# A change to a kernel

A Trainium2 kernel in Tile. Each change is traced through the code before it is run; then its result is given, and at the end why.

## The inputs

From the reference program:

~~~python
D_MODEL = 1024
BATCH = 1
SEQ = 256
DEPTH = 2
CHUNK = 64
D_A = 512
CONV_A_WIDTH = 31
D_B = 512
POOL_WINDOWS = (2, 4, 8, 16)
POOL_GROUPS = len(POOL_WINDOWS)
POOL_GROUP_DIM = D_B // POOL_GROUPS
D_MIX_EVEN = D_A + D_B
IN_EVEN = 2 * D_A + D_B
D_C = 512
CONV_C_WIDTH = 3
D_D = 512
SGU_BLOCK = 128
SGU_HEADS = 4
SGU_HEAD_DIM = D_D // SGU_HEADS
D_MIX_ODD = D_C + D_D
IN_ODD = 3 * D_C + 2 * D_D
D_FF_DENSE = 2816
N_EXPERTS = 8
TOP_K = 2
D_FF_EXPERT = 3584
ALPHA = (2 * DEPTH) ** 0.25
BETA = (8 * DEPTH) ** -0.25
LN_EPS = 1e-5
N_EVEN = (DEPTH + 1) // 2
N_ODD = DEPTH // 2
kernel_name = "hybrid_conv_pool_shortconv_sgu_moe_deepnorm"
~~~

The reference program's inputs, by name, type and shape:

~~~text
x: float32 [1, 256, 1024]
even_w_in: float32 [1, 1024, 1536]
even_conv_a_w: float32 [1, 31, 512]
even_conv_a_b: float32 [1, 512]
even_norm_a_g: float32 [1, 512]
even_norm_a_b: float32 [1, 512]
even_pool_w: float32 [1, 4, 128, 128]
even_pool_scale: float32 [1, 512]
even_w_out: float32 [1, 1024, 1024]
even_ln1_g: float32 [1, 1024]
even_ln1_b: float32 [1, 1024]
even_ffn_w_gate: float32 [1, 1024, 2816]
even_ffn_w_up: float32 [1, 1024, 2816]
even_ffn_w_down: float32 [1, 2816, 1024]
even_ln2_g: float32 [1, 1024]
even_ln2_b: float32 [1, 1024]
odd_w_in: float32 [1, 1024, 2560]
odd_conv_c_w: float32 [1, 3, 512]
odd_sgu_norm_g: float32 [1, 512]
odd_sgu_norm_b: float32 [1, 512]
odd_sgu_w: float32 [1, 4, 128, 128]
odd_sgu_b: float32 [1, 4, 128]
odd_w_out: float32 [1, 1024, 1024]
odd_ln1_g: float32 [1, 1024]
odd_ln1_b: float32 [1, 1024]
odd_router: float32 [1, 1024, 8]
odd_moe_w_gate: float32 [1, 8, 1024, 3584]
odd_moe_w_up: float32 [1, 8, 1024, 3584]
odd_moe_w_down: float32 [1, 8, 3584, 1024]
odd_ln2_g: float32 [1, 1024]
odd_ln2_b: float32 [1, 1024]
~~~

## The kernel

This version passes the check below. Parts that the changes do not touch are left out, as marked.

~~~python
from collections import deque
from contextlib import ExitStack
import concourse.bass as bass
import concourse.tile as tile
from concourse import mybir
from concourse._compat import with_exitstack
F32 = mybir.dt.float32
F32R = mybir.dt.float32r
I32 = mybir.dt.int32
U32 = mybir.dt.uint32
AF = mybir.ActivationFunctionType
OP = mybir.AluOpType
AX = mybir.AxisListType
PSUM = bass.MemoryType.PSUM
P = 128
T = 256
D = 1024
DB = D // P
FF = 2816
FE = 3584
NE = 8
ALPHA = 4.0 ** 0.25
EPS = 1e-5
WIN_TAPS = 31
E_TAPS = 6
LNS = ("even_ln1", "even_ln2", "odd_ln1")
RSQRT_SEED = 0x5F3759DF
HI_BUFS, LO_BUFS = 6, 5
LOOK_HI, LOOK_LO = 4, 3
# ... lines 30 to 36 stand in the diff
AHEAD = {"ft": (0, 50), "fd": (20, 24), "fa": (2, 17), "fc": (3, 48), "fe": (7, 50), "fb": (8, 56), "f0": (9, 16), "f1": (10, 60)}
IN_HI, IN_LO = (15, 16, 17), (18, 19)
TAIL, TAIL_HI, TAIL_LO = 12, 2, 1
RANK_AT = 1
FILL = (5, 2, 5, 4)
PUMPS = (9, 9, 10, 6, 10)
PLAIN_B, PLAIN_Y = 0, 1
HOLD_EARLY, HOLD_FF = 1, 9
CUT_FF, CUT_GATE = 3, 6
FIRST_CUT = 1
WARM = (6, 0, 0)
FAST1, HI1, LO1 = True, 5, 4
ZL = (1, 3)
TURN_AT = (6, 6)
CAPS = (64, 160, 128, 128, 64, 64, 64, 64)
STARTS = ((0, 0), (2, 2), (1, 6), (6, 4), (4, 6), (5, 8), (3, 10), (7, 12))
FBLOCKS = ((0, 1024), (1024, 1024), (2048, 1024), (3072, 512))
class Halves:
    def __init__(self, tiles):
        self.tiles = tiles
    def __getitem__(self, at):
        p, k, f = at
        if isinstance(k, int):
            return self.tiles[k // 4][p, k % 4, f]
        q = k.start // 4
        return self.tiles[q][p, k.start - 4 * q:k.stop - 4 * q, f]
@with_exitstack
def tile_trunk(ctx: ExitStack, tc: tile.TileContext, a: dict, out: bass.AP, caps=CAPS, starts=STARTS,
               stop=None, dump=None):
    nc = tc.nc
    te, ve, se, pe_, sy = nc.tensor, nc.vector, nc.scalar, nc.gpsimd, nc.sync
    ctx.enter_context(tc.manual_schedule())
    consts = ctx.enter_context(tc.tile_pool(name="consts", bufs=1))
    rawp = ctx.enter_context(tc.tile_pool(name="rawp", bufs=RAW_BUFS))
    hip = ctx.enter_context(tc.tile_pool(name="hip", bufs=HI_BUFS))
    lop = ctx.enter_context(tc.tile_pool(name="lop", bufs=LO_BUFS))
    tok = ctx.enter_context(tc.tile_pool(name="tok", bufs=1))
    small = ctx.enter_context(tc.tile_pool(name="small", bufs=4))
    early = ExitStack()
    fx = ctx.enter_context(tc.tile_pool(name="fx", bufs=1, side="right"))
    big = early.enter_context(tc.tile_pool(name="big", bufs=1))
    lnp = early.enter_context(tc.tile_pool(name="lnp", bufs=1))
    psum = ctx.enter_context(tc.tile_pool(name="psum", bufs=4, space=PSUM))
    def bank(tag="mm"):
        return psum.tile([P, 512], F32, name=tag, tag=tag)
    def mm(o, lhsT, rhs, start, stop):
        te.matmul(o, lhsT, rhs, start=start, stop=stop)
    chunks, slot_pools = [], {"ra": rawp}
    raws, his, los, ahead = {}, {}, {}, {}
    state = {"use": 0}
    def cols_chunk(w, c0):
        chunks.append((lambda: w[:, c0:c0 + 256].rearrange("(k p) f -> p k f", p=P), DB, 256))
    def rows_chunk(w, r0):
        chunks.append((lambda: w[r0:r0 + 256, :].rearrange("(k p) f -> p k f", p=P), 2, D))
    def block_chunk(w, r0, c0):
        chunks.append((lambda: w[r0:r0 + 512, c0:c0 + 512].rearrange("(k p) f -> p k f", p=P), 4, 512))
    def raw_half(n):
        c, h = divmod(n, 2)
        src, k, f = chunks[c]
        if c in ahead and ahead[c] in ("whi", "wlo"):
            if c not in raws:
                pool = hip if ahead[c] == "whi" else lop
                raws[c] = [pool.tile([P, k // 2, f], F32, name=ahead[c]) for _ in range(2)]
                for i, r in enumerate(raws[c]):
                    sy.dma_start(r, src()[:, i * k // 2:(i + 1) * k // 2, :])
            return raws[c][h]
        if c not in raws:
            tag = ahead.get(c, "raw")
            raws[c] = slot_pools[tag[:2]].tile([P, k, f], F32, name="raw", tag=tag)
            v = src()
            if c < FIRST_CUT:
                for i in range(2):
                    sy.dma_start(raws[c][:, :, i * P:(i + 1) * P], v[:, :, i * P:(i + 1) * P])
            elif c < len(chunks) - LAST_CUT:
                sy.dma_start(raws[c], v)
            else:
                for i in range(2):
                    sy.dma_start(raws[c][:, i * k // 2:(i + 1) * k // 2, :], v[:, i * k // 2:(i + 1) * k // 2, :])
        return raws[c][:, :, h * P:(h + 1) * P] if k == DB else raws[c][:, h * k // 2:(h + 1) * k // 2, :]
    spare = []
    made = {"hi": 0, "lo": 0}
    plain = set()
    def prep(hi_to, lo_to):
        hi_to, lo_to = (min(v, 2 * len(chunks) - 1) for v in (hi_to, lo_to))
        while made["hi"] <= hi_to:
            n = made["hi"]
            made["hi"] += 1
            r = raw_half(n)
            if n not in his and n not in plain:
                his[n] = hip.tile(list(r.shape), F32R, name="whi")
                se.activation(his[n], r, AF.Copy)
        while made["lo"] <= lo_to:
            n = made["lo"]
            made["lo"] += 1
            if n not in los and n not in plain:
                r = raw_half(n)
                los[n] = lop.tile(list(r.shape), F32R, name="wlo")
                ve.tensor_tensor(los[n], r, his[n].bitcast(F32), op=OP.subtract)
    def spare_half():
        if not spare:
            two = rawp.tile([P, 2, D], F32R, name="held", tag="raw")
            spare.extend((two[:, 0, :], two[:, 1, :]))
        return spare.pop(0)
    def hold(n):
        r = raw_half(n)
        for d in (his, los):
            if n not in d:
                d[n] = spare_half().rearrange("p (k f) -> p k f", k=r.shape[1])
                if d is his:
                    se.activation(his[n], r, AF.Copy)
                else:
                    ve.tensor_tensor(los[n], r, his[n].bitcast(F32), op=OP.subtract)
    def use(count=1):
        n = state["use"]
        state["use"] = n + count
        if count == 1:
            end = n > 2 * len(chunks) - TAIL
            prep(n + (TAIL_HI if end else LOOK_HI), n + (TAIL_LO if end else LOOK_LO))
# ... lines 155 to 157 left out
    def use_plain():
        n = state["use"]
        state["use"] = n + 1
        prep(n + LOOK_HI, n + LOOK_LO)
        return raw_half(n)
# ... lines 163 to 165 left out
    mg, mu, md = a["odd_moe_w_gate"][0], a["odd_moe_w_up"][0], a["odd_moe_w_down"][0]
# ... lines 167 to 194 left out
    for c in range(max(c1 for _, c1 in AHEAD.values())):
        if c in IN_HI + IN_LO:
            continue
        tag = min((v[0], t) for t, v in held_by.items() if t == "raw" or AHEAD[t][0] <= c < AHEAD[t][1])[1]
# ... lines 199 to 203 left out
    for n, g in enumerate(passes):
# ... lines 205 to 221 left out
    def expert(p, w, r0, nr, c0, ncol):
        def src():
            if p and p not in eid_reg:
                eid_reg[p] = sy.value_load(ctli[0:1, p:p + 1], min_val=0, max_val=NE - 1)
            if p == 0:
                v = w[0, r0:r0 + nr, c0:c0 + ncol]
            else:
                v = w[bass.ds(eid_reg[p], 1), r0:r0 + nr, c0:c0 + ncol].rearrange("o r f -> (o r) f")
            return v.rearrange("(k p) f -> p k f", p=P)
        chunks.append((src, nr // P, ncol))
    for what, p, f in plan:
        f0, nf = FBLOCKS[f]
        for h in range(nf // 256):
            if not any(n == P for _, n in _blocks(caps[p])):
                plain.update((2 * len(chunks), 2 * len(chunks) + 1))
            if what == "d":
                expert(p, md, f0 + h * 256, 256, 0, D)
            else:
                rows = D * 256 // nf
                expert(p, mg if what == "g" else mu, h * rows, rows, f0, nf)
# ... lines 242 to 244 left out
    def stay_warm(n, w, m=None):
        m = w[:, 0:512] if m is None else m
        b = bank("acc") if n else None
        for _ in range(n):
            mm(b[:, :m.shape[1]], w[:, 0:P], m, True, True)
    ev = ctx.enter_context(ExitStack())
    evp = ev.enter_context(tc.tile_pool(name="evp", bufs=1))
# ... lines 252 to 259 left out
    X = tok.tile([P, 2, D], F32, name="tok")
    for t in range(2):
        sy.dma_start(X[:, t, :], x_in[t * P:(t + 1) * P, :])
    ones = consts.tile([P, P], F32)
    ve.memset(ones, 1.0)
    ident = consts.tile([P, P], F32)
    ve.memset(ident, 1.0)
    pe_.affine_select(ident, ident, pattern=[[1, P]], compare_op=OP.is_equal, fill=0.0, base=0,
# ... lines 268 to 270 left out
    pe_.affine_select(upper, ones, pattern=[[1, P]], compare_op=OP.is_gt, fill=0.0, base=0,
                      channel_multiplier=-1)
    def bcast(src, n):
        return bass.AP(tensor=src.tensor, offset=src.offset, ap=[[0, P], [1, n]])
    def row_bcast(pool, src, n, name, tag=None):
        t = pool.tile([P, n], F32, name=name, tag=tag or name)
        pe_.dma_start(t, bcast(src, n))
# ... lines 278 to 284 left out
    def load_vecs():
        b = bank()
        te.transpose(b[:, 0:28], vrow, ident[:28, :28])
        te.transpose(b[:, 128:252], crow, ident[:124, :124])
        se.activation(vecs, b[:, 0:28], AF.Copy)
        se.activation(convw, b[:, 128:252], AF.Copy)
    def load_gains():
        b = bank("acc")
        te.transpose(b[:, 0:48], lrow, ident[:48, :48])
        se.activation(lnv, b[:, 0:48], AF.Copy)
    def split_T(src, dst, t):
        for q in range(2):
            b = bank()
            for k in range(4):
                te.transpose(b[:, k * P:(k + 1) * P], src[:, (4 * q + k) * P:(4 * q + k + 1) * P], ident)
# ... lines 300 to 302 left out
    def gained_T(dst, t, q, ln):
        bs = [bank("acc" if t else "mm") for _ in range(2)]
        for k in range(4):
            c = 4 * q + k
            o = bs[k // 2][:, k % 2 * P:(k % 2 + 1) * P]
            if t in quick:
                mm(o, X[:, t, c * P:(c + 1) * P], quick[t][0], True, True)
            else:
                te.transpose(o, X[:, t, c * P:(c + 1) * P], ident)
        for k in range(4):
            c = 4 * q + k
            o = bs[k // 2][:, k % 2 * P:(k % 2 + 1) * P]
            g, b = (lnv[:, 16 * LNS.index(ln) + i + c:][:, :1] for i in (0, 8))
            if k < 2:
                se.activation(dst[:, k, :], o, AF.Identity, scale=g, bias=b)
            else:
                ve.tensor_scalar(dst[:, k, :], o, g, b, op0=OP.mult, op1=OP.add)
    def turn_split(dst, ln):
        cs = {}
        def turn(t, q, part):
            h = dst[:, 4 * q:4 * q + 4, t * P:(t + 1) * P]
            if part == 0:
                cs[t, q] = evac[0][:, 512 * q:512 * (q + 1)].rearrange("p (k f) -> p k f", k=4)
                gained_T(cs[t, q], t, q, ln)
                se.activation(h, cs[t, q], AF.Copy)
# ... lines 328 to 331 left out
    def ws_tile(w, xT, b=None, t=None):
        wh, wl = w
        if b is None:
            b = bank()
# ... lines 336 to 338 left out
        for k in range(DB):
# ... lines 340 to 342 left out
            if k < DB - 1:
                mm(o, wh[:, k, :], x_, k == 0, False)
                mm(ol, wl[:, k, :], xl, False, False)
            else:
                mm(ol, wl[:, k, :], xl, False, False)
                mm(o, wh[:, k, :], x_, False, True)
        return b
    evac = []
    def combine(b, o=None):
        c = evac[0][:, 1024 + T * (evac[1] % 2):][:, 0:T]
        se.activation(c, b[:, T:], AF.Copy)
# ... lines 354 to 356 left out
        ve.tensor_tensor(o, b[:, :T], c, op=OP.add)
        return o
    def wm(o, lh, ll, wh, wl, start, stop):
        mm(o, lh, wh, start, False)
        mm(o, ll, wh, False, False)
        mm(o, lh, wl, False, stop)
    def split(dst_hi, dst_lo, y, scale=None):
        if scale is None:
            se.activation(dst_hi, y, AF.Copy)
            ve.tensor_tensor(dst_lo, y, dst_hi.bitcast(F32), op=OP.subtract)
        else:
            se.activation(dst_hi, y, AF.Copy, scale=scale)
            ve.scalar_tensor_tensor(dst_lo, y, scale, dst_hi.bitcast(F32), op0=OP.mult, op1=OP.subtract)
    def rstd_of(v):
        n = v.shape[1]
        def new(name):
            return small.tile([P, n], F32, name=f"{name}{n}", bufs=4 if n == 1 else 2)
        def times(y, h):
            u = new("ln_u")
            if n == 1:
                ve.tensor_scalar(u, y, y, h, op0=OP.mult, op1=OP.mult)
            else:
                ve.tensor_tensor(u, y, y, op=OP.mult)
                ve.tensor_tensor(u, u, h, op=OP.mult)
            return u
        e, y = new("ln_v"), new("ln_y")
        ve.tensor_scalar(e, v, EPS, None, op0=OP.add)
        ve.tensor_scalar(y.bitcast(I32), e.bitcast(I32), -0.5, float(RSQRT_SEED), op0=OP.mult, op1=OP.add)
        h = [new("ln_h") for _ in range(2)]
        for a_, f in zip(h, (-0.5, -1.6875)):
            ve.tensor_scalar(a_, e, f, None, op0=OP.mult)
        u, t, z, r = times(y, h[0]), new("ln_t"), new("ln_z"), new("ln_y")
        ve.scalar_tensor_tensor(t, u, 5.0 / 3.0, u, op0=OP.add, op1=OP.mult)
        ve.scalar_tensor_tensor(z, t, 1.25, y, op0=OP.add, op1=OP.mult)
        ve.scalar_tensor_tensor(r, times(z, h[1]), 2.25, z, op0=OP.add, op1=OP.mult)
        return r
    def aggregate(st):
        mv = small.tile([P, 2], F32, name="ln_mv", bufs=2)
        ve.bn_aggr(mv, st)
        return mv
    def half(h):
        return slice(h * 512, (h + 1) * 512)
    def stats(parts):
        st = small.tile([P, len(parts), 6], F32, name="ln_st")
        for i, s in enumerate(parts):
            ve.bn_stats(st[:, i, :], s)
        return aggregate(st)
    def residual(xres, acc, t, h, st):
        s = slice(h * 512, (h + 1) * 512)
        ve.scalar_tensor_tensor(xres[:, t, s], xres[:, t, s], ALPHA, acc, op0=OP.mult, op1=OP.add)
        ve.bn_stats(st[:, h, :], xres[:, t, s])
    quick = {}
    def unit(t, st, fast):
        r = X[:, t, :]
        quick.pop(t, None)
        mv = aggregate(st)
        off = small.tile([P, 1], F32, name="ln_off", bufs=2)
        if fast:
            ve.tensor_scalar(off, mv[:, 0:1], -1.0, None, op0=OP.mult)
            for h in range(2):
                s = slice(h * 512, (h + 1) * 512)
                se.activation(r[:, s], r[:, s], AF.Identity, bias=off)
            rs = rstd_of(mv[:, 1:2])
            diag = lnp.tile([P, P], F32, name="rstds", bufs=2)
            ve.tensor_scalar(diag, ident, rs, None, op0=OP.mult)
            quick[t] = diag, rs
            return
        rs = rstd_of(mv[:, 1:2])
        ve.tensor_scalar(off, mv[:, 0:1], rs, -1.0, op0=OP.mult, op1=OP.mult)
        for h in range(2):
            s = slice(h * 512, (h + 1) * 512)
            se.activation(r[:, s], r[:, s], AF.Identity, scale=rs, bias=off)
    def level(t):
        if t in quick:
            for h in range(2):
                r = X[:, t, half(h)]
                se.activation(r, r, AF.Copy, scale=quick[t][1])
    def affine(gb, t, h):
        r = X[:, t, half(h)]
        ve.tensor_tensor(r, r, gb[0][:, half(h)], op=OP.mult)
        ve.tensor_tensor(r, r, gb[1][:, half(h)], op=OP.add)
    def gains(which, rows):
        for i, w in enumerate(("_g", "_b")):
            pe_.dma_start(rows[:, i, :], bcast(a[which + w][0], D))
        return rows[:, 0, :], rows[:, 1, :]
    def residual_ln(acc, lhs, ws, which, turn, nxt, more, last=False):
        sts = [small.tile([P, 2, 6], F32, name="ln_st") for _ in range(2)]
# ... lines 444 to 446 left out
        def rows(t, upto):
            while left[t] and len(left[t]) > 2 * len(ws) - upto:
                h, i = left[t].pop(0)
                s = half(h)
                lh, ll = lhs(i, t)
                wm(acc[t][h], lh, ll, ws[i][0][:, 0, s], ws[i][1][:, 0, s], False, i == len(ws) - 1)
        rows(0, 8)
        rows(1, 8 if last else TURN_AT[0])
        for h in range(2):
            residual(X, acc[0][h], 0, h, sts[0])
        unit(0, sts[0], not last)
        residual(X, acc[1][0], 1, 0, sts[1])
        if last:
            residual(X, acc[1][1], 1, 1, sts[1])
# ... lines 461 to 465 left out
        if not last:
            residual(X, acc[1][1], 1, 1, sts[1])
        turn(0, 1, 1)
        at = state["use"]
        prep(state["use"] + (more if last or not FAST1 else HI1), made["lo"] - 1)
        unit(1, sts[1], FAST1 and not last)
        prep(state["use"] + more, state["use"] + (0 if last else more - 1 if not FAST1 else LO1))
# ... lines 473 to 489 left out
    def out_proj(yT, hook=None, plain_y=None):
        acc = [[bank("acc") for _ in range(2)] for _ in range(2)]
# ... lines 492 to 494 left out
        for i in range(4):
            w = use() if plain_y is None else use_plain()
            for t in range(2):
                if plain_y is None:
                    lh, ll = lhs(i, t)
                for h in range(2):
                    s = slice(h * 512, (h + 1) * 512)
                    if plain_y is not None:
                        mm(acc[t][h], plain_y[:, i, t * P:(t + 1) * P], w[:, 0, s], i == 0, False)
                        continue
                    wm(acc[t][h], lh, ll, w[0][:, 0, s], w[1][:, 0, s], i == 0, False)
            if hook is not None:
                hook(i)
        return acc, lambda i, t: lhs(4 + i, t), use(4)
    raw_half(0)
    raw_half(2)
    sy.dma_start(crow, a["even_conv_a_w"][0].rearrange("k (j p) -> (k j) p", p=P))
    for i, n in enumerate(names):
        sy.dma_start(vrow[4 * i:4 * i + 4, :], a[n][0].rearrange("(j p) -> j p", p=P))
    sy.dma_start(vrow[16:28, :], a["odd_conv_c_w"][0].rearrange("k (j p) -> (k j) p", p=P))
    m0 = evp.tile([P, 4, T], F32, name="m0")
    m1 = evp.tile([P, 4, P], F32, name="m1")
    ramp = evp.tile([P, 4, 16], F32, name="ramp", tag="prod", bufs=3)
# ... lines 518 to 524 left out
    xT = big.tile([P, DB, 2 * T], F32R, name="big")
    for t in range(2):
        split_T(X[:, t, :], xT, t)
# ... lines 528 to 530 left out
    sy.dma_start(gw, a["even_pool_w"][0].rearrange("g c d -> c g d"))
    for i, n in enumerate(n + w for n in LNS for w in ("_g", "_b")):
        sy.dma_start(lrow[8 * i:8 * i + 8, :], a[n][0].rearrange("(j p) -> j p", p=P))
# ... lines 534 to 563 left out
    held = [fx.tile([P, n, P], F32, name="diag", tag=tag) for n, tag in ((16, "ft"), (4 * E_TAPS - 16, "fd"))]
# ... lines 565 to 603 left out
    bs = [bank("acc") for _ in range(2)]
# ... lines 605 to 622 left out
    bs = [bank("acc") for _ in range(2)]
# ... lines 624 to 630 left out
    bs = [bank("acc") for _ in range(2)]
# ... lines 632 to 643 left out
    def conv_norm(i):
# ... lines 645 to 648 left out
        bs = []
# ... lines 650 to 653 left out
        mv = small.tile([P, 2, 2], F32, name="ln_mv2", bufs=1)
        for t, b in enumerate(bs):
            st = small.tile([P, 1, 6], F32, name="ln_st1", bufs=2)
            ve.bn_stats(st[:, 0, :], b)
            ve.bn_aggr(mv[:, t, :], st)
        rs = rstd_of(mv[:, :, 1])
# ... lines 660 to 664 left out
    def conv_out(q):
# ... lines 666 to 670 left out
        for jj in range(2):
            j = 2 * q + jj
            s = evp.tile([P, T], F32, name="prod", bufs=3)
            se.activation(s, b[:, jj * T:(jj + 1) * T], AF.Silu, scale=vec("even_norm_a_g", j),
                          bias=vec("even_norm_a_b", j))
# ... lines 676 to 712 left out
        ve.tensor_tensor(s, s, sg, op=OP.mult)
# ... lines 714 to 723 left out
    acc, lhs, ws = out_proj(yT, hook, yb if PLAIN_Y else None)
    ev.close()
    fe = ctx.enter_context(tc.tile_pool(name="fe", bufs=1, side="right"))
    evac.append(fe.tile([P, 2048], F32, name="evac", tag="fe"))
# ... lines 728 to 736 left out
    acc = [[bank("acc") for _ in range(2)] for _ in range(2)]
# ... lines 738 to 755 left out
    fy = ctx.enter_context(tc.tile_pool(name="fy", bufs=1, side="right"))
# ... lines 757 to 759 left out
    fc = fy.tile([P, 4, 512], F32, name="fc")
# ... lines 761 to 783 left out
    def gate_norm(t):
        mv = stats([vd[:, t, :]])
        rs = rstd_of(mv[:, 1:2])
# ... lines 787 to 789 left out
    residual_ln(acc, ff_lhs, ws, "even_ln2", turn_split(x2T, "even_ln2"), gate_rows, 4 + 3)
    evac[0] = fx.tile([P, 2048], F32, name="evac2", tag="fd")
    gb = gains("even_ln2", fe.tile([P, 2, D], F32, name="rows2", tag="fe"))
    if dumped("x2", early):
        return
    b = bank()
    for h in range(4):
        te.transpose(b[:, h * P:(h + 1) * P], sw[:, h, :], ident)
    se.activation(fb[:, 1024:1536], b, AF.Copy)
    yT = big.tile([P, DB, 2 * T], F32R, name="big")
    uT = fa[:, 1, :].rearrange("p (j t) -> p j t", j=4)
    for pair in range(2):
        for h in range(2):
            w = use()
# ... lines 804 to 808 left out
    for pair in range(2):
        for h in range(2):
            w = use()
            combine(ws_tile(w, x2T), vT[:, 2 * pair + h, :])
    for n in range(2):
        b = bank()
        for h in range(4):
            mm(b[:, h * P:(h + 1) * P], vd[:, n, h * P:(h + 1) * P], swT[:, h, :], True, True)
        s = fc[:, 3, :]
        ve.tensor_tensor(s, b, sbs, op=OP.add)
# ... lines 819 to 824 left out
    for pair in range(2):
        for h in range(2):
            w = use()
# ... lines 828 to 832 left out
            for k in (1, 2):
                ve.scalar_tensor_tensor(vT[:, j, :], gc[:, k:k + T], vecs[:, 16 + 4 * k + j:17 + 4 * k + j],
                                        vT[:, j, :], op0=OP.mult, op1=OP.add)
            affine(gb, pair, h)
    for pair in range(2):
        for h in range(2):
            w = use()
# ... lines 840 to 843 left out
    rt = lnp.tile([P, DB, NE], F32, name="rt")
    pe_.dma_start(rt, a["odd_router"][0].rearrange("(k p) e -> p k e", p=P))
    tri = [[0, 2], [1, NE]]
    iota_e2 = consts.tile([P, 2, NE], F32)
    pe_.iota(iota_e2, pattern=tri, base=0, channel_multiplier=0, allow_small_or_imprecise_dtypes=True)
    vals = consts.tile([P, 6, NE], F32)
    pe_.iota(vals[:, 4, :], pattern=[[1, NE]], base=0, channel_multiplier=0, allow_small_or_imprecise_dtypes=True)
    iota_p = consts.tile([P, NE, NE], F32)
    pe_.iota(iota_p, pattern=[[1, NE], [0, NE]], base=0, channel_multiplier=0,
             allow_small_or_imprecise_dtypes=True)
    keyofs = consts.tile([P, NE], F32)
    pe_.iota(keyofs, pattern=[[-1, NE]], base=NE - 1, channel_multiplier=0,
             allow_small_or_imprecise_dtypes=True)
    ve.memset(keyofs[:, 0:1], 65536.0)
    capt = consts.tile([P, NE], F32)
    for p in range(NE):
        ve.memset(capt[:, p:p + 1], float(caps[p]))
    slots = {}
# ... lines 862 to 865 left out
        slots[base, n] = t_
    def cst(shape, name, dt=F32):
        return consts.tile(shape, dt, name=name)
    m8, idx, idf = cst([P, 2, NE], "m8"), cst([P, 2, NE], "idx", U32), cst([P, 2, NE], "idf")
    xrT = []
    def logits_T(t, q, part):
        if part == 0:
            if not xrT:
                two = big.tile([P, 2, DB, P], F32, name="xrt", tag="big")
                xrT.extend(two[:, i] for i in range(2))
            gained_T(xrT[t][:, 4 * q:4 * q + 4, :], t, q, "odd_ln1")
    def logits(t, part):
        if part:
            return
        b = bank()
        for k in range(DB):
            mm(b[:, :NE], xrT[t][:, k, :], rt[:, k, :], k == 0, k == DB - 1)
        ve.max(m8[:, t, :], b[:, :NE])
        ve.max_index(idx[:, t, :], m8[:, t, :], b[:, :NE])
    se.activation(warm, warm, AF.Exp)
    acc, lhs, ws = out_proj(yT)
    gb = gains("odd_ln1", fx.tile([P, 2, D], F32, name="rows", tag="fd"))
    residual_ln(acc, lhs, ws, "odd_ln1", logits_T, logits, 4, True)
# ... lines 889 to 892 left out
    e1, e2, sel = cst([P, 2, NE], "e1"), cst([P, 2, NE], "e2"), cst([P, 2, NE], "sel")
    ve.tensor_tensor(e1, iota_e2, idf[:, :, 0:1].to_broadcast([P, 2, NE]), op=OP.is_equal)
    ve.tensor_tensor(e2, iota_e2, idf[:, :, 1:2].to_broadcast([P, 2, NE]), op=OP.is_equal)
    ve.tensor_tensor(sel, e1, e2, op=OP.add)
    sm = cst([P, 4, 2], "sm")
    ve.tensor_tensor(sm[:, 0, :], m8[:, :, 1], m8[:, :, 0], op=OP.subtract)
    se.activation(sm[:, 1, :], sm[:, 0, :], AF.Exp)
    se.activation(warm, sm[:, 1, 0:1], AF.Silu)
    b = bank()
    mm(b[:, 0:8], upper, sel[:, 0, :], True, True)
    mm(b[:, 8:16], upper, sel[:, 1, :], True, False)
    mm(b[:, 8:16], ones, sel[:, 0, :], False, True)
    bc = bank()
    mm(bc[:, 0:8], ones, sel[:, 0, :], True, False)
    mm(bc[:, 0:8], ones, sel[:, 1, :], False, True)
    stay_warm(WAIT[3], ws[-1][0][:, 0, :])
    s1, cnt = vals[:, 0:2, :], vals[:, 5, :]
    ve.scalar_tensor_tensor(s1, b[:, 0:16].rearrange("p (t e) -> p t e", t=2), 1.0, sel, op0=OP.add,
                            op1=OP.mult)
    gates = vals[:, 2:4, :]
    def gating():
        ve.tensor_scalar(sm[:, 2, :], sm[:, 1, :], 1.0, None, op0=OP.add)
        ve.reciprocal(sm[:, 2, :], sm[:, 2, :])
        ve.tensor_tensor(sm[:, 3, :], sm[:, 1, :], sm[:, 2, :], op=OP.mult)
        ve.tensor_tensor(e1, e1, sm[:, 2, :, None].to_broadcast([P, 2, NE]), op=OP.mult)
        ve.tensor_tensor(e2, e2, sm[:, 3, :, None].to_broadcast([P, 2, NE]), op=OP.mult)
        ve.tensor_tensor(gates, e1, e2, op=OP.add)
        ve.tensor_copy(cnt, bc[:, 0:8])
    mop = ctx.enter_context(tc.tile_pool(name="mop", bufs=2, reuse_waits="tile"))
# ... lines 922 to 944 left out
    def drain():
        while events or due:
            tick()
    def step(kept=0):
        tick(kept)
        n = state["use"]
        return use(), raw_half(n)
    valsP = cst([P, 6, NE], "valsP")
    s1P, gateP = valsP[:, 0:2, :], valsP[:, 2:4, :]
    oh = cst([P, NE, NE], "oh")
    sq = [P, NE, NE]
    ctli = cst([P, NE + 1], "ctli", I32)
    def ranking():
        key, rank = cst([P, NE], "key"), cst([P, NE], "rank")
        ve.scalar_tensor_tensor(key, cnt, 8.0, keyofs, op0=OP.mult, op1=OP.add)
        c = mop.tile([P, 6, NE, NE], F32, name="bypos", tag="mh", bufs=2)
        ve.tensor_tensor(c[:, 0], key[:, None, :].to_broadcast(sq), key[:, :, None].to_broadcast(sq), op=OP.is_gt)
        ve.tensor_reduce(rank, c[:, 0], axis=AX.X, op=OP.add)
        ve.tensor_tensor(oh, iota_p, rank[:, None, :].to_broadcast(sq), op=OP.is_equal)
        ve.tensor_tensor(c, oh[:, None, :, :].to_broadcast([P, 6, NE, NE]),
                         vals[:, :, None, :].to_broadcast([P, 6, NE, NE]), op=OP.mult)
        ve.tensor_reduce(valsP, c, axis=AX.X, op=OP.add)
        ve.tensor_tensor(key, valsP[:, 5, :], capt, op=OP.is_gt)
        ve.tensor_copy(ctli[:, 0:NE], valsP[:, 4, :])
        ve.tensor_reduce(ctli[:, NE:NE + 1], key, axis=AX.X, op=OP.max)
    blocks = [_blocks(c) for c in caps]
    Xg, Sg = {}, {}
    many = {}
    def nth(what):
        many[what] = many.get(what, -1) + 1
# ... lines 975 to 984 left out
    def slot64(i):
        if i % 4 == 0:
            return own()[:, 0:512].rearrange("p (k s) -> p k s", s=64)
        if "f1" not in many:
            many["f1"] = fx.tile([P, 3, DB, 64], F32, name="f1k", tag="f1")
        return many["f1"][:, i % 4 - 1]
    def own():
        if "fe" not in many:
            many["fe"] = fe.tile([P, 2048], F32, name="fek", tag="fe")
        return many["fe"]
    def picked(wide):
        i = nth(wide)
        if not wide:
            return slot64(i - 1) if i else mop.tile([P, DB, 64], F32, name="xg0", tag="xgw", bufs=1)
        return mop.tile([P, DB, 2 * P], F32R, name="xgw", bufs=1) if i % 2 else \
            fx.tile([P, DB, 2 * P], F32R, name="xgw2", tag="f0")
    def taker(p, wide):
        i = nth(("sgT", wide))
        if p in (0, last):
            return mop.tile([P, T], F32R if wide else F32, name="sgT", bufs=1)
        if not wide:
            return own()[:, 512 + T * (i % 6):][:, 0:T]
        return keep(fy, "fa")[:, 2:4, :].rearrange("p a (k s) -> p (a k) s", s=T)[:, i % 4, :]
    def plain_picked(xg, q, b):
        se.activation(xg[:, 4 * q:4 * q + 4, 0:b.shape[2]], b, AF.Copy)
    def first_picked(xg, q, b):
        for k in range(4):
            c = 4 * q + k
            g_, b_ = (lnv[:, 16 * LNS.index("odd_ln1") + i + c:][:, :1] for i in (0, 8))
            if k < 2:
                se.activation(xg[:, c, :], b[:, k, :], AF.Identity, scale=g_, bias=b_)
            else:
                ve.tensor_scalar(xg[:, c, :], b[:, k, :], g_, b_, op0=OP.mult, op1=OP.add)
    def gather(p, bi):
        base, n = blocks[p][bi]
        it, wide = slots[base, n], n == P
        S = mop.tile([P, 2, P], F32, name="S", bufs=2)
        sv = s1P if p else s1
# ... lines 1023 to 1025 left out
        if p == last:
            G = mop.tile([P, 2, P], F32, name="S", bufs=2)
# ... lines 1028 to 1031 left out
        def pick(q):
            b = bank()
            take()
            for k in range(4):
                for t in range(2):
                    mm(b[:, k * n:(k + 1) * n], X[:, t, (4 * q + k) * P:(4 * q + k + 1) * P], S[:, t, 0:n],
                       t == 0, t == 1)
            ks = slice(4 * q, 4 * q + 4)
# ... lines 1040 to 1044 left out
        def flip():
            b = bank()
            take()
            for t in range(2):
                te.transpose(b[:, t * P:(t + 1) * P], G[:, t, :], ident)
            o = Sg[p, bi] = taker(p, wide)
            frees(se.activation, o.bitcast(F32) if p == last else o, b[:, :T], AF.Copy)
# ... lines 1052 to 1056 left out
    sgate, mh = {}, {}
    def late():
        if "fd" not in many:
            many["fd"] = fx.tile([P, 2048], F32, name="fdk", tag="fd")
# ... lines 1061 to 1075 left out
    def project(what, p, f):
# ... lines 1077 to 1079 left out
        bs = []
        def sums(bi):
            if not bs:
                bs.extend([bank() for _ in range(nf // 512 if n == P else 1)] for _, n in blocks[p])
                take(n_banks)
            return bs[bi]
        def wide_mm(h, bi, w, raw):
            for j in range(kb):
                k = kb * h + j
                l = Xg[p, bi][:, k, :]
                for c, b in enumerate(sums(bi)):
                    s = slice(512 * c, 512 * c + 512)
                    wm(b, l[:, 0:P], l[:, P:2 * P], w[0][:, j, s], w[1][:, j, s], k == 0, k == DB - 1)
        def narrow_mm(h, bi, w, raw):
            for j in range(kb):
                k = kb * h + j
                for c in range(2):
                    mm(sums(bi)[0][64 * c:64 * c + 64, 0:half_f], Xg[p, bi][:, k, :],
                       raw[:, j, half_f * c:half_f * (c + 1)], k == 0, k == DB - 1)
        def slim_mm(h, bi, w, raw):
            for j in range(kb):
                k = kb * h + j
                for c in range(2):
                    at = 64 * (k % 2) + 32 * c
                    mm(sums(bi)[0][at:at + 32, 0:half_f], Xg[p, bi][:, k, 0:32],
                       raw[:, j, half_f * c:half_f * (c + 1)], k < 2, k >= DB - 2)
        over_halves(p, f, {P: wide_mm, 64: narrow_mm, 32: slim_mm}, n_banks)
        for bi, (base, n) in enumerate(blocks[p]):
            frees(shaped, p, f, what, bi, bs[bi] if n == P else [bs[bi][0][:, 0:half_f]], n=len(bs[bi]))
    def shaped(p, f, what, bi, vs):
        nf = FBLOCKS[f][1]
        wide, slim = blocks[p][bi][1] == P, blocks[p][bi][1] == 32
        if what == "g":
            if wide:
                s = row0(0, 2)[:, 0:nf]
            elif p == 0 or len(blocks[p]) > 1:
                s = mop.tile([P, 512], F32, name="sgate", bufs=1)
            else:
                s = row0(2 + nth("sgate") % 2)
            if not wide:
                s = s[0:64 if slim else P, 0:nf // 2]
            sgate[p, f, bi] = s
            if slim:
                v = vs[0]
                se.activation(s, v[64:P], AF.Copy)
                ve.tensor_tensor(s, v[0:64], s, op=OP.add)
                vs = [s]
            for i, v in enumerate(vs):
                n = v.shape[1]
                se.activation(s[:, n * i:n * (i + 1)], v, AF.Silu)
            return
        s = sgate.pop((p, f, bi))
        if slim:
            v = vs[0]
            for i in range(nf // 2 // T):
                t, c = own()[0:64, 512 + 5 * T * i:][:, 0:T], slice(T * i, T * (i + 1))
                se.activation(t, v[64:P, c], AF.Copy)
                ve.tensor_tensor(t, v[0:64, c], t, op=OP.add)
                ve.tensor_tensor(s[:, c], t, s[:, c], op=OP.mult)
        else:
            for i, v in enumerate(vs):
                c = slice(v.shape[1] * i, v.shape[1] * (i + 1))
                ve.tensor_tensor(s[:, c], v, s[:, c], op=OP.mult)
        mh.setdefault((p, f), {})[bi] = []
        for i in range(len(vs)):
            c = slice(vs[i].shape[1] * i, vs[i].shape[1] * (i + 1))
            later(TURNED_AT + i, turned, p, f, bi, s[:, c], banks=1)
    def turned(p, f, bi, s):
        b = bank()
        take()
        m, n = s.shape
        for k in range(n // P):
            te.transpose(b[:, k * m:(k + 1) * m], s[:, k * P:(k + 1) * P], ident[:m, :m])
        frees(parted if blocks[p][bi][1] == P else copied, p, f, bi, b[:, 0:n // P * m])
    def parted(p, f, bi, v):
        y = mop.tile([P, 4, 2 * P], F32R, name="mh", bufs=2)
        split(y[:, :, 0:P], y[:, :, P:2 * P], v.rearrange("p (k s) -> p k s", k=4))
        mh[p, f][bi].append(y)
    def copied(p, f, bi, v):
        if p:
            y = part_of(fy, "fb", 4, [512], F32)
        else:
            y = mop.tile([P, 512], F32, name="mh0", tag="mh", bufs=2) if f < starts[1][1] else row0(2 + f % 2)
# ... lines 1163 to 1166 left out
    def down(p, f):
        nf = FBLOCKS[f][1]
        for bi, (_, n) in enumerate(blocks[p]):
# ... lines 1170 to 1173 left out
        n_banks = sum((2 if n == P else 1) * spill[bi] for bi, (_, n) in enumerate(blocks[p]))
        new = [bi for bi in range(len(spill)) if f == 0 or spill[bi]]
        def sums(bi):
            if new:
                for i in new:
                    n = blocks[p][i][1]
                    macc[p, i] = [bank("mm" if spill[i] else "acc")[:, 0:256 if n == 32 else 512]
# ... lines 1181 to 1186 left out
        def wide_mm(j, bi, w, raw):
            l = rows[bi][j // 4][:, j % 4, :]
            for h in range(2):
                s = slice(h * 512, (h + 1) * 512)
                wm(sums(bi)[h], l[:, 0:P], l[:, P:2 * P], w[0][:, 0, s], w[1][:, 0, s], *ends_of(bi, j))
        def narrow_mm(j, bi, w, raw):
# ... lines 1193 to 1195 left out
            for c in range(P // n):
                mm(sums(bi)[0][n * c:n * c + n, :], rows[bi][0][:, at:at + n], raw[:, 0, 8 * n * c:8 * n * (c + 1)],
# ... lines 1198 to 1204 left out
        if f == NFB - 1:
# ... lines 1206 to 1210 left out
            if p == max((n0, i, q) for i, (q, n0) in enumerate(starts) if n0 == dict(starts)[p])[2]:
# ... lines 1212 to 1215 left out
        at = max(clock["n"] + 2, clock["free"])
# ... lines 1217 to 1228 left out
    def spilled(p, f, bi, banks):
        if f == 0:
            ysum[p, bi] = [part_of(fy, "fc", 4, [512], F32)[:, 0:b.shape[1]] for b in banks]
        for y, b in zip(ysum[p, bi], banks):
            if f == 0:
                ve.tensor_copy(y, b)
            else:
                ve.tensor_tensor(y, y, b, op=OP.add)
    parts = {}
    def settle(p, bi, h):
        y = (ysum if spills[p][bi] else macc)[p, bi][h]
        hi, lo = (keep(fy, "fa")[:, i, :] for i in range(2))
        split(hi, lo, y)
        parts[p, bi, h] = hi, lo
    def settled(p, bi):
# ... lines 1244 to 1246 left out
        b = macc[p, bi][0]
        y = parts[p, bi] = part_of(fy, "fc", 4, [512], F32)[:, 0:b.shape[1]]
        se.activation(y, b, AF.Copy)
    def gate(p, t):
        return gates[:, t, 0:1] if p == 0 else gateP[:, t, p:p + 1]
    def scatter(p, bi, t, h):
        b = bank()
        take()
        for i, y in enumerate(parts[p, bi, h]):
            mm(b, Sg[p, bi][:, t * P:(t + 1) * P], y, i == 0, i == 1)
        frees(taken, p, t, half(h), b)
    def scatter_few(p, bi, t, i):
        n = blocks[p][bi][1]
        for h in range(2):
            b, c = bank(), 64 // n * h + i
            take()
            r, b = slice(n * c, n * c + n), b[:, 0:8 * n]
            mm(b, Sg[p, bi][r, t * P:(t + 1) * P], parts[p, bi][r, :], True, True)
            frees(taken, p, t, slice(8 * n * c, 8 * n * c + 8 * n), b)
    def taken(p, t, s, b):
        r = total[0][:, t, s]
        ve.scalar_tensor_tensor(r, b, gate(p, t), r, op0=OP.mult, op1=OP.add)
    gathers = {}
    at = len(plan)
    for n, p in sorted([(plan.index(("g", p, 0)), p) for p, n0 in starts if n0], reverse=True):
        at = min(at, n - 1)
        for bi in reversed(range(len(blocks[p]))):
            at -= 1
            gathers[plan[at]] = (p, bi)
    total_at = plan.index(("d", starts[0][0], NFB - 1)) - 3
    flip = gather(0, 0)
    gating()
    prep(state["use"] + FILL[0], state["use"] + FILL[1])
    drain()
    for t in range(2):
        for h in range(2):
            affine(gb, t, h)
    later(4, flip)
    prep(state["use"] + FILL[2], state["use"] + FILL[3])
    total = []
    def start_total():
        total.append(fx.tile([P, 2, D], F32, name="total", tag="ft"))
# ... lines 1289 to 1334 stand in the diff
        take(0 if t else 1)
        mm(F[t, h], ident, total[0][:, t, half(h)], True, False)
    end = len(plan) - len(passes[-1])
    for n, item in enumerate(plan):
        if n == RANK_AT:
            later(4, ranking)
        if n == total_at:
# ... lines 1342 to 1352 stand in the diff
                    later(d, carry, t, h, banks=0 if t else 1)
        if n >= end:
            drain()
        if n == len(plan) - 1:
            for (t, h), d in CARRY.items():
                if d >= 4:
                    later(d - 3, carry, t, h, banks=0 if t else 1)
        if item[0] == "d":
            down(*item[1:])
        else:
            project(*item)
    drain()
    lnf = mop.tile([P, 2, D], F32, name="lnf", tag="xgw", bufs=1)
    for i, n in enumerate(("odd_ln2_g", "odd_ln2_b")):
        pe_.dma_start(lnf[:, i, :], bcast(a[n][0], D))
    for bi in range(len(blocks[last])):
        if spills[last][bi]:
            spilled(last, NFB - 1, bi, macc[last, bi])
        else:
            n = len(macc[last, bi])
            ysum[last, bi] = [row0(i) for i in range(n)]
            if n == 1:
                y, b = ysum[last, bi][0], macc[last, bi][0]
                se.activation(y[0:64], b[0:64], AF.Copy)
                ve.tensor_copy(y[64:P], b[64:P])
            else:
                se.activation(ysum[last, bi][0], macc[last, bi][0], AF.Copy)
                ve.tensor_copy(ysum[last, bi][1], macc[last, bi][1])
    for t in range(2):
        for h in range(2):
            nb = len(blocks[last])
            for bi in range(nb):
                if (t, h) not in F:
                    F[t, h] = bank()
                y, r = (ysum[last, bi][h], slice(0, P)) if blocks[last][bi][1] == P else \
# ... lines 1388 to 1414 stand in the diff
        "even_pool_scale", "even_w_out", "even_ln1_g", "even_ln1_b", "even_ffn_w_gate", "even_ffn_w_up",
        "even_ffn_w_down", "even_ln2_g", "even_ln2_b", "odd_w_in", "odd_conv_c_w", "odd_sgu_norm_g",
        "odd_sgu_norm_b", "odd_sgu_w", "odd_sgu_b", "odd_w_out", "odd_ln1_g", "odd_ln1_b", "odd_router",
        "odd_moe_w_gate", "odd_moe_w_up", "odd_moe_w_down", "odd_ln2_g", "odd_ln2_b"]
def kernel(**inputs):
    import numpy as _np
    import concourse.bacc as _bacc
    from concourse.bass_utils import run_bass_kernel_spmd as _run
    nc = _bacc.Bacc("TRN2", target_bir_lowering=False, num_devices=1)
    arrays, args = {}, {}
    for name in _INS:
        v = _np.ascontiguousarray(inputs[name])
        arrays[f"in_{name}"] = v
        args[name] = nc.dram_tensor(f"in_{name}", v.shape, mybir.dt.from_np(v.dtype), kind="ExternalInput").ap()
    o = nc.dram_tensor("out_0", (1, T, D), F32, kind="ExternalOutput").ap()
    with tile.TileContext(nc) as tc:
        tile_trunk(tc, args, o)
    r = _run(nc, [arrays], core_ids=[0])
    return r.results[0]["out_0"]
~~~

## The check

Each version is built for the chip and then run in the instruction-level simulator with its race detector on. The run must end, and the outputs must be finite and agree with the reference within bounds. A version can fail by a data race, a semaphore race, a deadlock, NaN or inf, wrong values, a read of memory that it has not written, or a refusal by the build. The simulator fills memory that was never written with NaN and refuses most reads of bytes that still belong to an earlier tile. Tile gives a tile its slot at its first write; tiles of one tag take their slots in the order in which the code first writes them, while other ready work may be reordered; a deadlock over slots is found when the kernel is built.

## Change 1, to the kernel above

~~~diff
--- before.py
+++ after.py
@@ -30,7 +30,6 @@
 RAW_BUFS = 8
 WAIT = (6, 12, 6, 2)
 CARRY = {(1, 0): 1, (1, 1): 2, (0, 0): 3, (0, 1): 3}
-IF_AT = 7
 CARRY_AT = 1
 TURNED_AT = 3
 LAST_CUT = 2
@@ -1289,46 +1288,6 @@
         for i in range(4):
             t, s = i // 2, slice(i % 2 * 512, (i % 2 + 1) * 512)
             later(1 + 3 * i, pe_.tensor_scalar, total[0][:, t, s], X[:, t, s], ALPHA, None, OP.mult)
-    def over_capacity():
-        R = total[0]
-        flag = nc.values_load(ctli[0:1, NE:NE + 1], min_val=0, max_val=1)
-        with tc.If(flag > 0):
-            capE, over = cst([P, NE], "capE"), cst([P, 2, NE], "over")
-            c = small.tile([P, NE, NE], F32, name="bypos", bufs=1)
-            ve.tensor_tensor(c, oh, capt[:, :, None].to_broadcast(sq), op=OP.mult)
-            ve.tensor_reduce(capE, c.rearrange("p a e -> p e a"), axis=AX.X, op=OP.add)
-            for t in range(2):
-                ve.tensor_tensor(over[:, t, :], s1[:, t, :], capE, op=OP.is_gt)
-            ve.tensor_tensor(over, over, gates, op=OP.mult)
-            xf = fx.tile([P, DB, T], F32, name="xf", tag="f0")
-            for t in range(2):
-                for q in range(2):
-                    b = bank()
-                    for k in range(4):
-                        te.transpose(b[:, k * P:(k + 1) * P], X[:, t, (4 * q + k) * P:(4 * q + k + 1) * P], ident)
-                    se.activation(xf[:, 4 * q:4 * q + 4, t * P:(t + 1) * P], b.rearrange("p (k f) -> p k f", k=4),
-                                  AF.Copy)
-            for e in range(NE):
-                with tc.For_i(0, FE, P) as f0:
-                    wgu = fy.tile([P, 2, DB, P], F32, name="fbgu", tag="fc")
-                    for i, w in enumerate((mg, mu)):
-                        sy.dma_start(wgu[:, i], w[e][:, bass.ds(f0, P)].rearrange("(k p) f -> p k f", p=P))
-                    wdt = fx.tile([P, D], F32, name="fbd", tag="f1")
-                    sy.dma_start(wdt, md[e][bass.ds(f0, P), :])
-                    bs = [bank(), bank()]
-                    for i in range(2):
-                        for k in range(DB):
-                            mm(bs[i][:, :T], wgu[:, i, k, :], xf[:, k, :], k == 0, k == DB - 1)
-                    s = mop.tile([P, 512], F32, name="fbh", tag="sgate", bufs=1)[:, 0:T]
-                    se.activation(s, bs[0][:, :T], AF.Silu)
-                    ve.tensor_tensor(s, s, bs[1][:, :T], op=OP.mult)
-                    for t in range(2):
-                        for h in range(2):
-                            sl = slice(h * 512, (h + 1) * 512)
-                            b = bank()
-                            mm(b, s[:, t * P:(t + 1) * P], wdt[:, sl], True, True)
-                            ve.scalar_tensor_tensor(R[:, t, sl], b, over[:, t, e:e + 1], R[:, t, sl], op0=OP.mult,
-                                                    op1=OP.add)
     F = {}
     def carry(t, h):
         F[t, h] = bank("acc" if t else "mm")
@@ -1342,11 +1301,6 @@
             start_total()
         if item in gathers:
             later(1, gather, *gathers[item])
-        if n == end - IF_AT:
-            drain()
-            for c in range(made["hi"] // 2, state["use"] // 2 + RAW_BUFS):
-                raw_half(2 * c)
-            over_capacity()
         if n == end - CARRY_AT:
             for (t, h), d in CARRY.items():
                 if d < 4:
@@ -1388,27 +1342,71 @@
                     (ysum[last, bi][0], slice(64 * h, 64 * h + 64))
                 mm(F[t, h], Sg[last, bi][r, t * P:(t + 1) * P].bitcast(F32), y[r],
                    bi == 0 and (t, h) not in CARRY, bi == nb - 1)
-    mv = small.tile([P, 2, 2], F32, name="ln_mv2", bufs=1)
-    less = small.tile([P, 2], F32, name="ln_less", bufs=1)
-    y = total[0]
-    for t in range(2):
-        st = small.tile([P, 2, 6], F32, name="ln_st")
-        for h in range(2):
-            if (t, h) not in CARRY:
-                ve.tensor_tensor(y[:, t, half(h)], F[t, h], y[:, t, half(h)], op=OP.add)
-                F[t, h] = y[:, t, half(h)]
-            ve.bn_stats(st[:, h, :], F[t, h])
-        ve.bn_aggr(mv[:, t, :], st)
-        ve.tensor_scalar(less[:, t:t + 1], mv[:, t, 0:1], -1.0, None, op0=OP.mult)
-        for h in range(2):
-            se.activation(y[:, t, half(h)], F[t, h], AF.Identity, bias=less[:, t:t + 1])
-    rs = rstd_of(mv[:, :, 1])
-    for t in range(2):
-        for h in range(2):
-            r = y[:, t, half(h)]
-            ve.scalar_tensor_tensor(r, r, rs[:, t:t + 1], lnf[:, 0, half(h)], op0=OP.mult, op1=OP.mult)
-            ve.tensor_tensor(r, r, lnf[:, 1, half(h)], op=OP.add)
-            sy.dma_start(out[0][t * P:(t + 1) * P, half(h)], r)
+    def final_norm(src):
+        y = total[0]
+        mv = small.tile([P, 2, 2], F32, name="ln_mv2", bufs=1)
+        less = small.tile([P, 2], F32, name="ln_less", bufs=1)
+        for t in range(2):
+            st = small.tile([P, 2, 6], F32, name="ln_st")
+            for h in range(2):
+                ve.bn_stats(st[:, h, :], src[t, h])
+            ve.bn_aggr(mv[:, t, :], st)
+            ve.tensor_scalar(less[:, t:t + 1], mv[:, t, 0:1], -1.0, None, op0=OP.mult)
+            for h in range(2):
+                se.activation(y[:, t, half(h)], src[t, h], AF.Identity, bias=less[:, t:t + 1])
+        rs = rstd_of(mv[:, :, 1])
+        for t in range(2):
+            for h in range(2):
+                r = y[:, t, half(h)]
+                ve.scalar_tensor_tensor(r, r, rs[:, t:t + 1], lnf[:, 0, half(h)], op0=OP.mult, op1=OP.mult)
+                ve.tensor_tensor(r, r, lnf[:, 1, half(h)], op=OP.add)
+                sy.dma_start(out[0][t * P:(t + 1) * P, half(h)], r)
+    def over_capacity():
+        flag = nc.values_load(ctli[0:1, NE:NE + 1], min_val=0, max_val=1)
+        with tc.If(flag > 0):
+            R = fe.tile([P, 2, D], F32, name="redo", tag="fe")
+            for t in range(2):
+                for h in range(2):
+                    se.activation(R[:, t, half(h)], F[t, h], AF.Copy)
+            capE, over = cst([P, NE], "capE"), cst([P, 2, NE], "over")
+            c = small.tile([P, NE, NE], F32, name="bypos", bufs=1)
+            ve.tensor_tensor(c, oh, capt[:, :, None].to_broadcast(sq), op=OP.mult)
+            ve.tensor_reduce(capE, c.rearrange("p a e -> p e a"), axis=AX.X, op=OP.add)
+            for t in range(2):
+                ve.tensor_tensor(over[:, t, :], s1[:, t, :], capE, op=OP.is_gt)
+            ve.tensor_tensor(over, over, gates, op=OP.mult)
+            xf = fx.tile([P, DB, T], F32, name="xf", tag="f0")
+            for t in range(2):
+                for q in range(2):
+                    b = bank("acc")
+                    for k in range(4):
+                        te.transpose(b[:, k * P:(k + 1) * P], X[:, t, (4 * q + k) * P:(4 * q + k + 1) * P], ident)
+                    se.activation(xf[:, 4 * q:4 * q + 4, t * P:(t + 1) * P], b.rearrange("p (k f) -> p k f", k=4),
+                                  AF.Copy)
+            for e in range(NE):
+                with tc.For_i(0, FE, P) as f0:
+                    wgu = fy.tile([P, 2, DB, P], F32, name="fbgu", tag="fc")
+                    for i, w in enumerate((mg, mu)):
+                        sy.dma_start(wgu[:, i], w[e][:, bass.ds(f0, P)].rearrange("(k p) f -> p k f", p=P))
+                    wdt = fx.tile([P, D], F32, name="fbd", tag="f1")
+                    sy.dma_start(wdt, md[e][bass.ds(f0, P), :])
+                    gu = bank().rearrange("p (i t) -> p i t", i=2)
+                    for i in range(2):
+                        for k in range(DB):
+                            mm(gu[:, i, :], wgu[:, i, k, :], xf[:, k, :], k == 0, k == DB - 1)
+                    s = mop.tile([P, 512], F32, name="fbh", tag="sgate", bufs=1)[:, 0:T]
+                    se.activation(s, gu[:, 0, :], AF.Silu)
+                    ve.tensor_tensor(s, s, gu[:, 1, :], op=OP.mult)
+                    for t in range(2):
+                        for h in range(2):
+                            sl = slice(h * 512, (h + 1) * 512)
+                            b = bank()
+                            mm(b, s[:, t * P:(t + 1) * P], wdt[:, sl], True, True)
+                            ve.scalar_tensor_tensor(R[:, t, sl], b, over[:, t, e:e + 1], R[:, t, sl], op0=OP.mult,
+                                                    op1=OP.add)
+            final_norm({(t, h): R[:, t, half(h)] for t in range(2) for h in range(2)})
+    final_norm(F)
+    over_capacity()
 def _blocks(c):
     return [(i, P) for i in range(0, c - P + 1, P)] + ([(c - c % P, c % P)] if c % P else [])
 _INS = ["x", "even_w_in", "even_conv_a_w", "even_conv_a_b", "even_norm_a_g", "even_norm_a_b", "even_pool_w",
~~~

### Trace

1. The diff, hunk by hunk.
- Hunk 1 drops the constant `IF_AT`.
- Hunk 2 removes the old `over_capacity`, which added into `total[0]` and took "mm" banks, fx "f0" and "f1", fy "fc" and mop "sgate" inside `tc.If`.
- Hunk 3 removes its call at `n == end - IF_AT`, with a `drain()` and a `raw_half` prefetch loop.
- Hunk 4 wraps the last LayerNorm as `final_norm(src)`, drops the branch for keys outside `CARRY`, and calls `final_norm(F)`. It then calls a new `over_capacity`. Inside `tc.If` this takes `R` (fe tag "fe"), copies from the four `F` banks, transposes into `bank("acc")`, puts gate and up in one "mm" bank `gu`, and calls `final_norm` again with a second store to `out`.

2. Does the dropped branch lose the residual? `CARRY` holds (1,0), (1,1), (0,0), (0,1), with delays 1, 2, 3, 3, all below 4. All four `carry` calls are therefore scheduled at `end - CARRY_AT`, and `(t, h) not in CARRY` was never true. The first `final_norm(F)` matches the old code.

3. What goes with hunk 3? The `drain()` flushed pending events and the loop issued weight DMAs early. `raw_half` still loads a chunk on first demand (`if c not in raws`), and `if n >= end: drain()` remains. The overflow sum no longer enters `total[0]` before `carry`; it now enters `R` after it. `F` holds the residual plus all routed sums, so `R = F + overflow` is the same total.

4. Which PSUM slots do the `F` tiles hold? The pool is `bufs=4` with tags "mm" and "acc", each tile [128, 512] fp32, which is 2 KiB and one bank. Eight slots fill the eight banks. `F[t, h] = bank("acc" if t else "mm")` puts F[0,0] and F[0,1] in two "mm" slots, and F[1,0] and F[1,1] in two "acc" slots. Their last readers were the main-path norm. They are now `se.activation(R[:, t, half(h)], F[t, h], AF.Copy)` inside the If, so these four slots stay occupied when the block begins.

5. Do the "acc" transposes find slots? The loop over t, q takes four tiles: b0 (0,0), b1 (0,1), b2 (1,0), b3 (1,1). The `macc` banks of `last` were copied to `ysum` before the If, which leaves two slots free. b0 and b1 take those. b2 and b3 can take the same two after the `se.activation(xf...)` copies, which wait only on their own transposes. Those copies follow the four `R` copies on ScalarE, and the `R` copies wait on no transpose, so no cycle forms among instructions.

6. Do the "mm" tiles of the loop body fit? One trip takes `gu` and four `b`, five tiles in all. The old body took six with four slots free. With F[0,0] and F[0,1] counted as held, two slots remain.
- `gu` takes slot A, and its last reader is `ve.tensor_tensor(s, s, gu[:, 1, :])`.
- b(0,0) takes slot B. Its matmul reads `s` and so already follows that reader.
- b(0,1) takes A, b(1,0) takes B after the first `scalar_tensor_tensor`, and b(1,1) takes A.

Every release precedes its next need in program order. Trips run f0 = 0, 128, …, 3456, which is 28 per expert. The last slice ends at 3584 = FE.

7. Can a tile inside the block be handed a slot of an `F` tile? An `F` tile is first written outside the If and last read inside a branch that may be skipped. Where its release then lies, and whether the round of four slots makes an inner tile wait for that very slot, the Trainium skill does not say. If the release sits after the block and a third "acc" or "mm" tile needed an `F` slot, the build would find a slot cycle. Steps 5 and 6 show that two slots per tag suffice, and the change to `bank("acc")` and a single `gu` lowers the demand to that.

8. Are two groups in one bank correct? `gu[:, 0, :]` is columns 0–255 and `gu[:, 1, :]` is 256–511. Group i=0 runs k=0..7 to its end, and only then does i=1 start with `k == 0`. The Trainium skill, "PSUM — Partial Sum Buffer", states that a first matmul clears the bank's written-bits but not its data, and that matmuls complete in program order. Group 0 receives no further matmul, so its sum survives. Group 1 overwrites at k=0 and accumulates afterwards. The ScalarE read of columns 0–255 and the VectorE read of 256–511 share a bank, but the VectorE op reads `s`, which the Silu writes. The Silu against group 1's matmuls is a same-bank pair on one tile, which Tile serializes.

9. Is `R` legal and written first? [128, 2, 1024] fp32 is 8192 bytes per partition, equal to the [128, 2048] tiles of tag "fe", so the slot does not grow. The previous holder "fek" from `own()` is read by the expert passes through `Xg` or `Sg`, all written before the If. All four quarters of `R` are written by the copies before `scalar_tensor_tensor` reads them. The accumulate has one PSUM input, `b`.

10. The remaining tags.
- "f0" (`xf`, 8 KiB), "f1" and "fc" (`wgu`, 8 KiB) keep their old shapes.
- `ysum` may live in "fc" or `row0`, and that of `last` is last read by the final matmuls into `F`. `row0`, `keep` and `part_of` are left out.
- `lnf` holds mop "xgw", which the block does not request.
- `ln_mv2` and `ln_less` have `bufs=1`, and their tiles from the first `final_norm` are fully read there.
- `X`, `oh`, `capt`, `s1` and `gates` are written long before, and `R` spares `X`.

11. Are the two stores to `out` ordered? The inner `se.activation(y[:, t, half(h)], src[t, h], ...)` overwrites `total[0]`, which the first `sy.dma_start(out..., r)` reads. Tile makes that write wait for the DMA's completion. The Trainium skill, "DMA: Bandwidth & Descriptors", states that the full semaphore count means the data has landed. The second store of each quarter reads `r` after that write, so it follows the first store of the same bytes.

12. Do both paths give the right value? With flag 0 the output is the first norm of `F`, which nothing inside alters. With flag 1 the first norm overwrites `total[0]`, but `R` is copied from `F`, still intact in PSUM because the norm only reads it. The second norm replaces all four quarters.

13. Weighing. No printed line yields a certain fault. The riskiest new access is the read of the `F` banks inside the If while inner tiles draw from the same tags. It is closed by `b = bank("acc")` and the single `gu = bank()`, which need only the two free slots per tag. The remaining risk is a slot cycle at build over releases across the If boundary, for the `F` banks or the one-slot tags. The forecast is a pass.

Verdict before the run: it passes the check (chance of passing: 62 in 100).

### Result

The version deadlocked.

~~~text
DeadlockException: Deadlock detected!
Tile mm_9202 (needed by I-9185, BassTileLoopBlock from kernel.py::1387) is waiting for a slot of tag 'mm' (without tag= or offset=, a tile's tag is its name) of pool 'psum' (bufs=4); only 2 of that tag's slots are held (by mm_9043, mm_9045), but this control-flow block can't start until as many are free as its body uses.
If the tiles on a line above must be live at the same time, raise bufs= for their tag or give some of them another tag.
  line 1428, in kernel: with tile.TileContext(nc) as tc:
~~~

## Trying a fix

The message says that a `BassTileLoopBlock` cannot start: `mm_9043` and `mm_9045` hold 2 of the 4 "mm" slots. Only F[0,0] and F[0,1] fit them, since change 1 reads `F` inside `tc.If` through the `R` copies, and the slots are still counted as held when the inner loop asks. One trip of `For_i` takes `gu` and four `b`, five tiles, so it uses all 4 slots; 2 are free. Step 6 reused slots tile by tile, but the block claims its slots before it starts. The four "acc" transposes stand before that loop, not in it; F[1,0] and F[1,1] hold two of the four "acc" slots. The repair tried here ends every use of `F` before the block. Filling `R` ahead of the If does so for both tags.

~~~diff
--- before.py
+++ after.py
@@ -1363,10 +1363,10 @@
                 sy.dma_start(out[0][t * P:(t + 1) * P, half(h)], r)
     def over_capacity():
+        R = fe.tile([P, 2, D], F32, name="redo", tag="fe")
+        for t in range(2):
+            for h in range(2):
+                se.activation(R[:, t, half(h)], F[t, h], AF.Copy)
         flag = nc.values_load(ctli[0:1, NE:NE + 1], min_val=0, max_val=1)
         with tc.If(flag > 0):
-            R = fe.tile([P, 2, D], F32, name="redo", tag="fe")
-            for t in range(2):
-                for h in range(2):
-                    se.activation(R[:, t, half(h)], F[t, h], AF.Copy)
             capE, over = cst([P, NE], "capE"), cst([P, 2, NE], "over")
             c = small.tile([P, NE, NE], F32, name="bypos", bufs=1)
~~~

All four `F` banks now have their last reader before the If, so "mm" and "acc" each offer four slots, enough for five rotating "mm" tiles and four "acc" tiles. `R` crosses the boundary in tag "fe", which the block does not request, and adds no bytes. The main risk is another one-slot tag, such as "f0", "f1" or "fc", whose holder lies in left-out lines, or the repeated norm inside the If. Its earlier `small` tiles are finished outside, which favours a pass. Chance of passing: 83 in 100.

The patched version passed the check.

The run confirms that ending the reads of `F` before `tc.If` removes the deadlock; the patched version was not run on a chip. This cures the fault, at the price of four ScalarE copies and a filled `R` also with flag 0. "so it uses all 4 slots" is inferred: the message shows a demand above two. The message names no "acc" tile, so fewer "mm" tiles per trip might also do.

## Why change 1 failed

The rule comes from the message: a control-flow block "can't start until as many are free as its body uses". That a tile from outside which is last read inside `tc.If` still counts as held there is not in its words: it is read from the two holders that it names, whose copies into `R` stand before the loop, and the patched run bears it out. The kernel before the change ran `drain()` and `over_capacity()` at `end - IF_AT`, before any `carry`, so no `F` bank existed and even its six-tile body could start.

On a chip. The build stops while the instructions are being ordered, so no program exists and nothing reaches a chip.

The trace in hindsight. Step 6 counted correctly that "two slots remain", then rotated five tiles through slots A and B and concluded "Every release precedes its next need in program order." That assumed a loop body is given slots tile by tile, like straight-line code.

Step 7 raised the release of `F` across the If, left it open, and still closed with "two slots per tag suffice". Step 13 repeated this, named a slot cycle at build as the remaining risk, and still forecast a pass. The printed code gave no support for it: the old body ran with no `F` bank held, the new one had two of the four "mm" slots held, and one trip of a `For_i` nested in an `If` made five `bank()` tiles.

Step 3 noted the `drain()` and the earlier position but not that this position kept `F` out of PSUM. Step 5's two-slot claim for "acc" was not refuted: the build stopped at the "mm" loop, whose matmuls read `xf`, and the message names no "acc" tile.

To carry over. When a change makes a tile from outside a `tc.If` get its last read inside or after it, count that tile's slot as held for the loops in the block. Do not size the loop by the fewest tiles that must be live at one moment: this five-tile body started with all four slots of its tag free and did not start with two.
